# A change to a kernel

A Trainium2 kernel in Tile for eight cores. Each change is traced through the code before it is run; then its result is given, and at the end why.

## The inputs

From the reference program:

~~~python
D_MODEL = 2048
BATCH = 1
SEQ = 512
DEPTH = 2
N_MIXERS = 2
NORM_EPS = 1e-6
ATT_HEADS = 16
ATT_HEAD_DIM = 128
ATT_WIDTH = ATT_HEADS * ATT_HEAD_DIM
IDX_HEADS = 16
IDX_HEAD_DIM = 64
TOPK_MAX = 256
Q_BLOCK = 128
A_IN = 4 * ATT_WIDTH + IDX_HEADS * IDX_HEAD_DIM + IDX_HEAD_DIM + IDX_HEADS
REL_BUCKETS = 32
REL_MAX_DIST = 128
SSM_EXPAND = 2
SSM_INNER = SSM_EXPAND * D_MODEL
SSM_HEAD_DIM = 64
SSM_HEADS = SSM_INNER // SSM_HEAD_DIM
SSM_GROUPS = 8
SSM_STATE = 128
SSM_CONV = 4
SSM_CHUNK = 128
SSM_CONV_CH = SSM_INNER + 2 * SSM_GROUPS * SSM_STATE
B_IN = SSM_INNER + SSM_CONV_CH + SSM_HEADS
N_A_LAYERS = (DEPTH + N_MIXERS - 1) // N_MIXERS
N_B_LAYERS = DEPTH // N_MIXERS
kernel_name = "hybrid_dsa_ssd_interleaved"
_drawn_inputs = setup_float32
def setup_float32(seed: int = 0) -> dict:
    key = jax.random.key(0)
    ks = jax.random.split(key, 16)
    f32 = jnp.float32
    x = jax.random.normal(ks[0], (BATCH, SEQ, D_MODEL), f32)
    norm_w = 1.0 + 0.02 * jax.random.normal(ks[1], (DEPTH, D_MODEL), f32)
    a_w_in = jax.random.normal(ks[2], (N_A_LAYERS, D_MODEL, A_IN), f32) * D_MODEL ** -0.5
    a_w_out = jax.random.normal(ks[3], (N_A_LAYERS, ATT_WIDTH, D_MODEL), f32) * ATT_WIDTH ** -0.5
    rel_bias = 0.5 * jax.random.normal(ks[4], (REL_BUCKETS, ATT_HEADS), f32)
    b_w_in = jax.random.normal(ks[5], (N_B_LAYERS, D_MODEL, B_IN), f32) * D_MODEL ** -0.5
    b_conv_w = jax.random.normal(ks[6], (N_B_LAYERS, SSM_CONV, SSM_CONV_CH), f32) * SSM_CONV ** -0.5
    b_conv_b = 0.01 * jax.random.normal(ks[7], (N_B_LAYERS, SSM_CONV_CH), f32)
    dt0 = jnp.exp(jax.random.uniform(ks[8], (N_B_LAYERS, SSM_HEADS), f32,
                                     math.log(1e-3), math.log(1e-1)))
    b_dt_bias = dt0 + jnp.log(-jnp.expm1(-dt0))
    b_a_log = jnp.log(jax.random.uniform(ks[9], (N_B_LAYERS, SSM_HEADS), f32, 1.0, 16.0))
    b_d = 1.0 + 0.1 * jax.random.normal(ks[10], (N_B_LAYERS, SSM_HEADS), f32)
    b_norm_w = 1.0 + 0.02 * jax.random.normal(ks[11], (N_B_LAYERS, SSM_INNER), f32)
    b_w_out = jax.random.normal(ks[12], (N_B_LAYERS, SSM_INNER, D_MODEL), f32) * SSM_INNER ** -0.5
    final_norm_w = 1.0 + 0.02 * jax.random.normal(ks[13], (D_MODEL,), f32)
    return {"x": x, "norm_w": norm_w, "a_w_in": a_w_in, "a_w_out": a_w_out, "rel_bias": rel_bias,
            "b_w_in": b_w_in, "b_conv_w": b_conv_w, "b_conv_b": b_conv_b, "b_dt_bias": b_dt_bias,
            "b_a_log": b_a_log, "b_d": b_d, "b_norm_w": b_norm_w, "b_w_out": b_w_out,
            "final_norm_w": final_norm_w}
def setup_float32(seed=0):
    import zlib
    import numpy as np
    out = dict(_drawn_inputs(seed))
    spreads = {}
    factors = {'b_conv_b': 5.589, 'b_norm_w': 4.043, 'final_norm_w': 2.774}
    for name, (base, spread) in spreads.items():
        noise = np.random.default_rng([zlib.crc32(name.encode()), seed]).standard_normal(out[name].shape)
        drawn = base * np.exp(spread * noise) if base else spread * noise
        out[name] = __import__('jax').numpy.asarray(drawn.astype(out[name].dtype))
    for name, factor in factors.items():
        out[name] = (out[name] * factor).astype(out[name].dtype)
    return out
def setup_inputs():
    return {k: jnp.asarray(v).astype(jnp.bfloat16) for k, v in setup_float32(0).items()}
~~~

## The kernel

This version passes the check below. Parts that the changes do not touch are left out, as marked.

~~~python
import math
import numpy as np
import ml_dtypes
from concourse import mybir
import concourse.bass as bass
BF = mybir.dt.bfloat16
F32 = mybir.dt.float32
AF = mybir.ActivationFunctionType
ALU = mybir.AluOpType
AX = mybir.AxisListType
NEG = -1e30
EPS = 1e-6
D = 2048
# ... lines 14 to 25 left out
class _InOrder:
    def __init__(self, tc, engine):
        self._tc, self._engine, self._last = tc, engine, None
    def __getattr__(self, name):
        fn = getattr(self._engine, name)
        return lambda *args, **kw: self.chain(fn(*args, **kw))
    def chain(self, ins):
        if self._last is not None:
            self._tc.add_manual_dep(
                ins.ins, self._last,
                mybir.DependencyInfo(mybir.DependencyClass.NoSync, mybir.DependencyReason.DATA),
                reason="program order")
        self._last = ins.ins.name
        return ins
def _tables():
    bf = ml_dtypes.bfloat16
    eye = np.eye(128, dtype=np.float32)
    triu = np.triu(np.ones((128, 128), np.float32))
    q = np.arange(128)[:, None] % 64
    delta = (q == np.arange(64)[None, :]).astype(np.float32)
# ... lines 46 to 49 left out
    onehot = np.zeros((33, 640), np.float32)
    onehot[np.where(n >= 0, bucket, 32), np.arange(640)] = 1.0
    cb = np.concatenate([eye, triu, delta], axis=1).astype(bf)
    row = np.arange(128)[:, None]
    half, i, p = row // 64, row % 64 // 16, row % 16
    u = np.arange(368)[None, :]
    causal = np.where(half * 256 + u <= 128 * i + p + 112, 0.0, NEG).astype(np.float32)
    return cb, onehot.astype(bf), eye, causal
def kernel(tc, ins, outs):
    nc = tc.nc
    G = [list(range(8))]
# ... lines 61 to 66 stand in the diff
    eye_d = nc.inline_tensor(eye_np, name="tab_eye")
    cau_d = nc.inline_tensor(causal_np, name="tab_causal")
    skew_d = nc.dram_tensor("skew_scratch", [2, 128 * 640], BF)
    x_d = ins["x"][0]
    awi = ins["a_w_in"][0]
    bwi = ins["b_w_in"][0]
    def after(ins_from, trig):
        tc.add_manual_dep(
            ins_from.ins, trig.ins.name,
            mybir.DependencyInfo(mybir.DependencyClass.Sync, mybir.DependencyReason.DATA),
            reason="load behind an exchange")
    from contextlib import ExitStack
    st = ExitStack()
    with st:
        P = st.enter_context(tc.sbuf_pool(name="keep", bufs=1))
        PS = st.enter_context(tc.psum_pool(name="psum", bufs=1))
        def acc(name):
            return PS.tile([128, 512], F32, name=name, tag="acc", bufs=4)
        def sm(name):
            return PS.tile([128, 512], F32, name=name, tag="sm", bufs=2)
        def tp(name):
            return PS.tile([128, 1024], BF, name=name, tag="tp", bufs=2)
        def keep(shape, dt, name, bufs=1, tag=None):
            return P.tile(shape, dt, name=name, tag=tag or name, bufs=bufs)
        pa_cm = tc.sbuf_pool(name="phase_a", bufs=1)
        A = pa_cm.__enter__()
        px_cm = tc.sbuf_pool(name="phase_x", bufs=1)
        X = px_cm.__enter__()
        def at(shape, dt, name, tag=None, bufs=1):
            return A.tile(shape, dt, name=name, tag=tag or name, bufs=bufs)
        def xt_(shape, dt, name, tag=None, bufs=1):
            return X.tile(shape, dt, name=name, tag=tag or name, bufs=bufs)
        iq_all = at([128, 8, 64], BF, "iq_all")
        ik_all = at([128, 8, 64], BF, "ik_all")
        mask_all = at([128, 4, 2, 256], BF, "mask_all")
        oA = [keep([128, 8, 258], BF, f"oA{i}") for i in range(4)]
# ... lines 103 to 136 stand in the diff
        vb = at([128, 16 + 256 + 4], BF, "vb")
        onesf = keep([128, 128], F32, "onesf")
        GP.memset(onesf[:], 1.0)
        oneb = keep([128, 128], BF, "oneb")
        nc.vector.memset(oneb[:], 1.0)
        mhalf = keep([128, 4], F32, "mhalf")
        GP.memset(mhalf[:], -0.5)
        def rsqrt_cols(ss, n, width, name):
            t = P.tile([128, 4], F32, name=name + "_m", tag="rs_m", bufs=4)
            GP.tensor_scalar(t[:, 0:n], ss, 1.0 / width, EPS, op0=ALU.mult, op1=ALU.add)
            r = P.tile([128, 4], F32, name=name, tag="rs_r", bufs=16)
            GP.tensor_tensor(out=r[:, 0:n], in0=t[:, 0:n], in1=mhalf[:, 0:n], op=ALU.pow)
            return r
# ... lines 150 to 157 stand in the diff
        for _ in range(10):
            PE.matmul(wps[:].rearrange("p (a b) -> p a b", a=4), lhsT=oneb[:], rhs=oneb[:].unsqueeze(1).to_broadcast([128, 4, 128]), start=True, stop=True)
        Th = at([128, 2, 512], BF, "Th")
        skews = []
        for h in range(2):
            vr = xt_([128, 640], BF, f"vr{h}")
            p1, p2 = acc("vr1"), sm("vr2")
            lw = relb[:, h:h + 1].to_broadcast([33, 128])
            PE.matmul(p1[:], lhsT=lw, rhs=onehot[:, 0:512], start=True, stop=True)
            PE.matmul(p2[:, 0:128], lhsT=lw, rhs=onehot[:, 512:640], start=True, stop=True)
            nc.scalar.activation(vr[:, 0:512], p1[:], AF.Copy)
            nc.scalar.activation(vr[:, 512:640], p2[:, 0:128], AF.Copy)
            skews.append(vr)
        nwp = tp("nwp")
        PE.transpose(nwp[:, 0:16], nw_r[:], idb[0:16, 0:16])
        nw0 = at([128, 16], F32, "nw0")
        nc.vector.tensor_copy(nw0[:], nwp[:, 0:16])
        xT = at([128, 16, 512], BF, "xT")
        ss0 = at([128, 4], F32, "ss0")
        for j in range(4):
            for hf in range(2):
                t = PS.tile([128, 1024], BF, name="xtp", tag="acc", bufs=4)
                for k8 in range(8):
                    k = hf * 8 + k8
                    PE.transpose(t[:, k8 * 128:(k8 + 1) * 128], x_n[j][:, k * 128:(k + 1) * 128], idb)
                js = slice(j * 128, (j + 1) * 128)
                nc.vector.tensor_tensor(
                    out=xT[:, hf * 8:hf * 8 + 5, js], in0=t[:, 0:640].rearrange("p (k t) -> p k t", k=5),
# ... lines 186 to 194 left out
        def send(dst, src, sem, wait=True, **kw):
            inc = cc.remote_dma_broadcast_einops(dst, src, remote_sem=cc.sems[sem], **kw)
            GP.chain(cc.last_trigger)
            if wait:
                cc.wait_inc(cc.sems[sem], inc, acquire=[dst])
            return cc.last_trigger
        st_cc = tc.collective(replica_groups=G, sems=11,
                              shared_outs=[iq_all[:], ik_all[:], mask_all[:]] + [t[:] for t in oA] + [t[:] for t in hA])
        cc = st_cc.__enter__()
        ps = acc("iq_ps")
        for k in range(16):
            PE.matmul(ps[:], lhsT=w_iq[:, k, :], rhs=xT[:, k, :], start=k == 0, stop=k == 15)
        xown = at([128, 16, 2, 4, 16], BF, "xown")
        for e in range(2):
            nc.vector.tensor_copy(xown[:, :, e], xT[:].rearrange("p k (i s t) -> p k i (s t)", i=4, s=8)[:, :, :, bass.ds(pid_v * 16, 16)])
        iqs = at([128, 8, 4, 16], BF, "iqs")
        nc.vector.tensor_copy(iqs[:].rearrange("q s i p -> q i s p"), ps[:].rearrange("q (i s p) -> q i s p", i=4, s=8))
        ps = sm("ik_ps")
        for k in range(16):
            PE.matmul(ps[:, 0:64], lhsT=w_ik[:, k].rearrange("p e c -> p (e c)"), rhs=xown[:, k, 0].rearrange("p i t -> p (i t)"), start=k == 0, stop=k == 15)
        iks = at([128, 64], BF, "iks")
        nc.vector.tensor_copy(iks[:], ps[:, 0:64])
        send(iq_all[:], iqs[:].rearrange("q s i p -> q s (i p)"), 0, rearrange="R q S f -> S q R f")
        trig_iq = send(ik_all[:], iks[:], 10, repeat="R p f -> S p R f")
        ps = sm("iw_ps")
        for k in range(16):
            PE.matmul(ps[:, 0:16], lhsT=xown[:, k].rearrange("p e i t -> p (e i t)"), rhs=w_iw[:, k, :], start=k == 0, stop=k == 15)
        iw = at([128, 8], F32, "iw")
        iwv = ps[:, 0:16].rearrange("q (r e) -> q r e", e=2)
        nc.vector.tensor_copy(iw[0:64, :], iwv[0:64, :, 0])
        nc.vector.tensor_copy(iw[64:128, :], iwv[64:128, :, 1])
        wd = at([128, 8, 64], BF, "wd")
        nc.vector.tensor_tensor(out=wd[:], in0=delta.unsqueeze(1).to_broadcast([128, 8, 64]),
# ... lines 228 to 267 stand in the diff
        def yt(shape, dt, name, tag=None, bufs=1):
            return Y.tile(shape, dt, name=name, tag=tag or name, bufs=bufs)
        rs0 = rsqrt_cols(ss0[:], 4, D, "rs0")
        def proj(w, c, name):
            ps = acc(name)
            for k in range(16):
                PE.matmul(ps[:], lhsT=w[:, k, c * 128:(c + 1) * 128], rhs=xT[:, k, :], start=k == 0, stop=k == 15)
            return ps
        qT = at([128, 2, 512], BF, "qT")
        kT = at([128, 2, 512], BF, "kT")
# ... lines 278 to 296 stand in the diff
        nc.vector.tensor_copy(ikT[:].rearrange("p (i r t) -> p r i t", i=4, r=8), ik_all[:].rearrange("p r (i t) -> p r i t", i=4))
        rel = [yt([128, 512], BF, f"rel{r}", tag="rel", bufs=4) for r in range(8)]
        sc_ps = sm("sc_ps")
        def combine(r):
            for hf in range(2):
                PE.matmul(sc_ps[hf * 64:hf * 64 + 64, 0:256], lhsT=wd[:, r, :], rhs=rel[r][:, hf * 256:hf * 256 + 256], start=r == 0, stop=r == 7)
        for r in range(8):
# ... lines 304 to 316 stand in the diff
        tcol = tp("tcol")
        for c in range(6):
            PE.transpose(tcol[:, c * 8:(c + 1) * 8], rw[:, c * 128:(c + 1) * 128], idb[0:8, 0:8])
        cols = keep([128, 6, 8], F32, "cols")
        nc.scalar.activation(cols[:], tcol[:, 0:48].rearrange("p (c r) -> p c r", c=6), AF.Copy)
        vf = keep([128, 16 + 256 + 4], F32, "vf")
        nc.scalar.activation(vf[:], vb[:], AF.Copy)
        dtb, fnw, dcol = vf[:, 0:8], vf[:, 16:272], vf[:, 272:276]
        arow = keep([128, 8], F32, "arow")
        nc.scalar.activation(arow[:], vf[:, 8:16], AF.Exp)
        nc.scalar.activation(arow[:], arow[:], AF.Copy, scale=-1.0)
        La = yt([64, 128], F32, "La")
# ... lines 329 to 334 stand in the diff
                src_ = score if r == 0 else work
                nc.vector.max(m8[:], src_[:])
                if r < 15:
# ... lines 338 to 343 stand in the diff
        scaled(qT[:, 0, :], proj(w_q, 0, "q_ps"), 128 ** -0.5)
        rounds(9, 14)
        scaled(qT[:, 1, :], proj(w_q, 1, "q_ps"), 128 ** -0.5)
        rounds(14, 16)
        cand = yt([64, 132], F32, "cand")
        Lav, Lbv = La[:].rearrange("p (r e) -> p e r", e=8), Lb[:].rearrange("p (r e) -> p e r", e=8)
        for e in range(8):
# ... lines 351 to 353 left out
        thr = yt([128, 1], F32, "thr")
        nc.vector.tensor_reduce(out=thr[0:64, :], in_=cand[:, 0:129], axis=AX.X, op=ALU.max)
        nc.vector.tensor_copy(thr[64:128, :], thr[0:64, :])
        msk = yt([128, 256], BF, "msk")
        nc.vector.tensor_scalar(msk[:], score[:], thr[:], NEG, op0=ALU.is_lt, op1=ALU.mult)
        inc = 0
        for hf in range(2):
            inc += cc.remote_dma_broadcast_einops(mask_all[:, :, hf, :], msk[hf * 64:hf * 64 + 64, :], remote_sem=cc.sems[1],
                                                  repeat="R (i p) f -> S (R p) i f", sizes={"i": 4, "p": 16})
# ... lines 363 to 379 stand in the diff
                PE.matmul(ps[:, 0:256], lhsT=xT[:, k, j * 128:(j + 1) * 128], rhs=w_v[:, k, :], start=k == 0, stop=k == 15)
            nc.scalar.activation(v_n[:, j, :], ps[:, 0:256], AF.Copy, scale=rs0[:, j:j + 1])
        def gproj(j):
            ps = acc("g_ps")
            js = slice(j * 128, (j + 1) * 128)
            for c in range(2):
                for k in range(16):
                    PE.matmul(ps[:, c * 128:(c + 1) * 128], lhsT=w_g[:, k, c * 128:(c + 1) * 128], rhs=xT[:, k, js], start=k == 0, stop=k == 15)
            gh = yt([128, 2, 128], F32, "gh", bufs=2)
            th = yt([128, 2, 128], F32, "gth", bufs=2)
            nc.vector.scalar_tensor_tensor(gh[:], ps[:, 0:256].rearrange("p (c t) -> p c t", c=2), 0.5,
                                           rrow[:, js].unsqueeze(1).to_broadcast([128, 2, 128]), op0=ALU.mult, op1=ALU.mult)
            nc.scalar.activation(th[:], gh[:], AF.Tanh)
            nc.vector.scalar_tensor_tensor(sg[:, :, js], th[:], 1.0, gh[:], op0=ALU.add, op1=ALU.mult)
        pns = {}
        def logits(i):
            W = (i + 1) * 128
            ts = slice(i * 128, (i + 1) * 128)
            for h in range(2):
                lg = acc("lg")
                PE.matmul(lg[:, 0:W], lhsT=qT[:, h, ts], rhs=kT[:, h, 0:W], start=True, stop=False)
                PE.matmul(lg[:, 0:W], lhsT=idb, rhs=Th[:, h, 512 - W:512], start=False, stop=i == 0)
                if i:
                    PE.matmul(lg[:, 0:W], lhsT=idb, rhs=mask_all[:, i].rearrange("p h f -> p (h f)")[:, 0:W], start=False, stop=True)
                mx = keep([128, 1], F32, f"mx{i}{h}", tag="mx", bufs=4)
                nc.vector.tensor_reduce(out=mx[:], in_=lg[:, 0:W], axis=AX.X, op=ALU.max, negate=True)
                pr = keep([128, 512], BF, f"pr{i}{h}", tag="pr", bufs=2)
                sm_ = keep([128, 1], F32, f"sme{i}{h}", tag="sme", bufs=4)
# ... lines 408 to 434 left out
        def wout(i):
            ps = acc("wo_ps")
# ... lines 437 to 445 left out
            sq = P.tile([128, 256], BF, name=f"wsq{i}", tag="wsq", bufs=2)
# ... lines 447 to 450 left out
        def wout_fin(i):
            hp, sq, xb = wos[i]
# ... lines 453 to 457 left out
            xt = tp("xbt")
            for j in range(2):
                PE.transpose(xt[:, j * 128:(j + 1) * 128], xb[:, j * 128:(j + 1) * 128], idb)
            nc.scalar.activation(xnat[i][:], xt[:, 0:256], AF.Copy)
# ... lines 462 to 466 left out
        wBz = wB("wBz", pid * 512, 512, trig_o)
# ... lines 468 to 473 left out
        trig_h = cc.last_trigger
# ... lines 475 to 479 left out
        gproj(3)
        logits(3)
        py_cm.__exit__(None, None, None)
        pa_cm.__exit__(None, None, None)
        Bp = st.enter_context(tc.sbuf_pool(name="phase_b", bufs=1, reuse_waits="tile"))
        def bt(shape, dt, name, bufs=2, tag=None):
# ... lines 486 to 492 stand in the diff
        sd = bt([128, 8, 64], F32, "sd", 1)
        T = [dict() for _ in range(4)]
        def gathered_rs(buf, f, width, name):
            s = bt([128, 4], F32, name + "_s", 1)
            nc.vector.tensor_reduce(out=s[:, 0:1], in_=buf[:, :, f:f + 2], axis=AX.XY, op=ALU.add)
            return rsqrt_cols(s[:, 0:1], 1, width, name)
        def group(i, specs, name, mid=None):
            ps = acc(name)
            for c, (w, c0) in enumerate(specs):
                if c == 2 and mid is not None:
                    mid()
                for k in range(16):
# ... lines 505 to 511 stand in the diff
            if i == 0:
                GP.memset(xc[:, :, 0:3], 0.0)
            else:
                GP.tensor_copy(xc[:, :, 0:3], T[i - 1]["xc"][:, :, 128:131])
            pd = sm("dt_ps")
            for k in range(16):
                PE.matmul(pd[:, 0:8], lhsT=hA[i][:, k // 2, (k % 2) * 128:(k % 2 + 1) * 128], rhs=wBd[:, k, :], start=k == 0, stop=k == 15)
            rp = sm("rb_ps")
            row_of(rp[:, 0:128], rs[:, 0:1], f"dg1_{i}")
            rb = t["rb"] = bt([128, 128], F32, "rb")
            nc.scalar.activation(rb[:], rp[:, 0:128], AF.Copy)
            d0 = bt([128, 8], F32, "d0")
            nc.vector.scalar_tensor_tensor(d0[:], pd[:, 0:8], rs[:, 0:1], dtb, op0=ALU.mult, op1=ALU.add)
            dt = t["dt"] = bt([128, 8], F32, "dt")
            nc.scalar.activation(dt[:], d0[:], AF.Softplus)
            dA = bt([128, 8], F32, "dA")
            nc.vector.tensor_tensor(out=dA[:], in0=dt[:], in1=arow[:], op=ALU.mult)
            hi = t["hi"] = bt([128, 8], BF, "hi")
# ... lines 530 to 535 stand in the diff
        def projxx(i):
            xc, rb = T[i]["xc"], T[i]["rb"]
            pg = group(i, [(wBx, c * 128) for c in range(4)], "x_ps")
            nc.vector.tensor_tensor(out=xc[:, 0:4, 3:131], in0=pg[:].rearrange("p (c t) -> p c t", c=4),
                                    in1=rb[:].unsqueeze(1).to_broadcast([128, 4, 128]), op=ALU.mult)
        def projz(i, mid=None):
            t = T[i]
            pg = group(i, [(wBz, c * 128) for c in range(4)], "z_ps", mid)
            zz = bt([128, 4, 128], F32, "zz", 1)
            nc.vector.scalar_tensor_tensor(zz[:], pg[:].rearrange("p (c t) -> p c t", c=4), 0.5,
                                           t["rb"][:].unsqueeze(1).to_broadcast([128, 4, 128]), op0=ALU.mult, op1=ALU.mult)
            thz = bt([128, 4, 128], F32, "thz", tag="thc")
            nc.scalar.activation(thz[:], zz[:], AF.Tanh)
            sz = t["sz"] = bt([128, 4, 128], BF, "sz")
            nc.vector.scalar_tensor_tensor(sz[:], thz[:], 1.0, zz[:], op0=ALU.add, op1=ALU.mult)
        def conv(i):
            t = T[i]
            xc, hi, lo = t["xc"], t["hi"], t["lo"]
            pc = sm("acs_ps")
            PE.matmul(pc[:, 0:8], lhsT=triu, rhs=hi[:], start=True, stop=False)
# ... lines 556 to 562 stand in the diff
                for q, c in enumerate(cs):
                    o_ = ps[:, q * 128:(q + 1) * 128]
                    PE.matmul(o_, lhsT=dcv[:, c, 4, :], rhs=oneb[:], start=True, stop=False)
                    for k in range(4):
                        PE.matmul(o_, lhsT=dcv[:, c, k, :], rhs=xc[:, c, k:k + 128], start=False, stop=k == 3)
                thc = bt([128, 4, 128], F32, "thc")
                pv_ = ps[:, 0:n * 128].rearrange("p (c t) -> p c t", c=n)
                nc.scalar.activation(thc[:, 0:n, :], pv_, AF.Tanh)
                nc.vector.scalar_tensor_tensor(xs[:, cs[0]:cs[-1] + 1, :], thc[:, 0:n, :], 1.0, pv_, op0=ALU.add, op1=ALU.mult)
            E = t["E"] = bt([128, 8, 128], BF, "E", 1)
            Eo = t["Eo"] = bt([128, 8, 128], BF, "Eo", 1)
            cd = t["cd"] = bt([128, 8], F32, "cd")
            for q in range(2):
                R = acc("R_ps")
                for hh in range(4):
                    h = q * 4 + hh
                    o_ = R[:, hh * 128:(hh + 1) * 128]
                    PE.matmul(o_, lhsT=hi[:, h:h + 1].to_broadcast([128, 128]), rhs=triu, start=True, stop=False)
                    PE.matmul(o_, lhsT=lo[:, h:h + 1].to_broadcast([128, 128]), rhs=triu, start=False, stop=True)
                Rv = R[:].rearrange("p (h t) -> p h t", h=4)
# ... lines 583 to 585 left out
                arg = bt([128, 4, 128], F32, "arg", tag="thc")
                nc.vector.tensor_tensor(out=arg[:], in0=Rv, in1=mneg[:].unsqueeze(1).to_broadcast([128, 4, 128]), op=ALU.add)
                for hh in range(4):
                    h = q * 4 + hh
                    nc.scalar.activation(E[:, h, :], arg[:, hh, :], AF.Exp, bias=nacs[:, h:h + 1])
        def turn(i):
            t = T[i]
            xs = t["xs"]
# ... lines 594 to 600 stand in the diff
            PE.matmul(pcb[:, 0:128], lhsT=xs[:, 4, :], rhs=xs[:, 5, :], start=True, stop=True)
            cbm = t["cbm"] = bt([128, 128], BF, "cbm")
            nc.scalar.activation(cbm[:], pcb[:, 0:128], AF.Copy)
        def ssd(i):
            t = T[i]
            xs, E, Eo, xtp, xt, cbm = t["xs"], t["E"], t["Eo"], t["xtp"], t["xt"], t["cbm"]
            Gm = bt([128, 8, 128], BF, "Gm", 1)
            nc.vector.tensor_tensor(out=Gm[:], in0=E[:], in1=cbm[:].unsqueeze(1).to_broadcast([128, 8, 128]), op=ALU.mult)
            if i:
                Ch = bt([128, 8, 128], BF, "Ch", 1)
                nc.vector.tensor_tensor(out=Ch[:], in0=Eo[:], in1=xs[:, 5, :].unsqueeze(1).to_broadcast([128, 8, 128]), op=ALU.mult)
                stb = T[i - 1]["stb"]
            y = acc("y_ps")
            for c in range(4):
                PE.matmul(y[:, c * 128:(c + 1) * 128], lhsT=dsk[:, c, :], rhs=xs[:, c, :], start=c == 0, stop=False)
            for h in range(8):
                o_ = y[(h % 2) * 64:(h % 2 + 1) * 64, (h // 2) * 128:(h // 2 + 1) * 128]
                PE.matmul(o_, lhsT=xt[:, h, :], rhs=Gm[:, h, :], start=False, stop=i == 0 and h > 5)
# ... lines 619 to 630 stand in the diff
                xd = bt([128, 8, 64], BF, "xd", 1)
                GP.tensor_tensor(out=xd[:], in0=xt[:], in1=E[:, :, 127].unsqueeze(2).to_broadcast([128, 8, 64]), op=ALU.mult)
                S = sm("S_ps")
                PE.matmul(S[:], lhsT=Bn[:], rhs=xd[:].rearrange("p h c -> p (h c)"), start=True, stop=True)
                Sv = S[:].rearrange("p (h c) -> p h c", h=8)
                if i == 0:
                    nc.vector.tensor_copy(state[:], Sv)
                else:
                    GP.tensor_tensor(out=sd[:], in0=state[:], in1=t["cd"][:].unsqueeze(2).to_broadcast([128, 8, 64]), op=ALU.mult)
                    nc.vector.tensor_tensor(out=state[:], in0=Sv, in1=sd[:], op=ALU.add)
                stb = t["stb"] = bt([128, 8, 64], BF, "stb")
                nc.scalar.activation(stb[:], state[:], AF.Copy)
        def ssd_fin(i):
            sq, up = T[i]["sq"], T[i]["up"]
            s1 = sm("uss_ps")
# ... lines 646 to 658 stand in the diff
            x2 = bt([128, 256], F32, "x2", 1)
            nc.vector.scalar_tensor_tensor(x2[:], ps[:, 0:256], rs[:, 0:1], xnat[i][:], op0=ALU.mult, op1=ALU.add)
            fp = bt([128, 258], BF, "fp")
            ssf = bt([128, 1], F32, "ssf")
            sqo = bt([128, 256], BF, "sqo", 1)
            nc.scalar.activation(sqo[:], x2[:], AF.Square, accum_out=ssf[:])
            nc.vector.tensor_tensor(out=fp[:, 0:256], in0=x2[:], in1=fnw, op=ALU.mult)
            put_sum(fp, 256, ssf[:])
# ... lines 667 to 681 stand in the diff
        projxx(0)
        pvt(3)
        projz(0, lambda: pv(3))
        wout(2)
# ... lines 686 to 696 stand in the diff
        for i in range(1, 4):
# ... lines 698 to 703 stand in the diff
                projx(i + 1)
                projxx(i + 1)
                ssd(i)
            else:
                out_mm(2, 0, 20)
                turn(3)
                ssd(3)
# ... lines 711 to 720 left out
        st_cc.__exit__(None, None, None)
~~~

## The check

Each version is built for the chip and then run in the instruction-level simulator with its race detector on. The run must end, and the outputs must be finite and agree with the reference within bounds. A version can fail by a data race, a semaphore race, a deadlock, NaN or inf, wrong values, a read of memory that it has not written, or a refusal by the build. The simulator fills memory that was never written with NaN and refuses most reads of bytes that still belong to an earlier tile. Tile gives a tile its slot at its first write; tiles of one tag take their slots in the order in which the code first writes them, while other ready work may be reordered; a deadlock over slots is found when the kernel is built.

## Change 1, to the kernel above

~~~diff
--- before.py
+++ after.py
@@ -61,6 +61,7 @@
     PE = _InOrder(tc, nc.tensor)
     AC = _InOrder(tc, nc.scalar)
     GP = _InOrder(tc, nc.gpsimd)
+    SP = _InOrder(tc, nc.sync)
     cb_np, oh_np, eye_np, causal_np = _tables()
     cb_d = nc.inline_tensor(cb_np, name="tab_cb")
     oh_d = nc.inline_tensor(oh_np, name="tab_oh")
@@ -103,34 +104,35 @@
         hA = [keep([128, 8, 258], BF, f"hA{i}") for i in range(4)]
         x_n = [xt_([128, 2048], BF, f"x_n{j}") for j in range(4)]
         cb = keep([128, 320], BF, "cb")
-        nc.sync.dma_start(out=cb[:], in_=cb_d[:, :])
+        SP.dma_start(out=cb[:], in_=cb_d[:, :])
+        idb, triu, delta = cb[:, 0:128], cb[:, 128:256], cb[:, 256:320]
+        SP.dma_start(out=x_n[0][:], in_=x_d[0:128, :])
         relb = xt_([33, 2], BF, "relb")
         nc.vector.memset(relb[:], NEG)
-        nc.sync.dma_start(out=relb[0:32, :], in_=ins["rel_bias"][:, :])
+        SP.dma_start(out=relb[0:32, :], in_=ins["rel_bias"][:, :])
         onehot = xt_([33, 640], BF, "onehot")
-        nc.sync.dma_start(out=onehot[:], in_=oh_d[:, :])
+        SP.dma_start(out=onehot[:], in_=oh_d[:, :])
         nw_r = xt_([16, 128], BF, "nw_r")
-        nc.sync.dma_start(out=nw_r[:], in_=ins["norm_w"][0].rearrange("(k p) -> k p", p=128))
-        for j in range(4):
-            nc.sync.dma_start(out=x_n[j][:], in_=x_d[j * 128:(j + 1) * 128, :])
-        idb, triu, delta = cb[:, 0:128], cb[:, 128:256], cb[:, 256:320]
+        SP.dma_start(out=nw_r[:], in_=ins["norm_w"][0].rearrange("(k p) -> k p", p=128))
+        for j in range(1, 4):
+            SP.dma_start(out=x_n[j][:], in_=x_d[j * 128:(j + 1) * 128, :])
         pid = nc.sync.partition_id()
         pid_v = nc.vector.partition_id()
         w_iq = xt_([128, 16, 128], BF, "w_iq")
-        nc.sync.dma_start(out=w_iq[:], in_=awi[:, bass.ds(pid * 128 + 8192, 128)].rearrange("(k p) c -> p k c", p=128))
+        SP.dma_start(out=w_iq[:], in_=awi[:, bass.ds(pid * 128 + 8192, 128)].rearrange("(k p) c -> p k c", p=128))
         w_ik = at([128, 16, 2, 64], BF, "w_ik")
-        nc.sync.dma_start(out=w_ik[:, :, 0, :], in_=awi[:, 9216:9280].rearrange("(k p) c -> p k c", p=128))
+        SP.dma_start(out=w_ik[:, :, 0, :], in_=awi[:, 9216:9280].rearrange("(k p) c -> p k c", p=128))
         w_iw = at([128, 16, 16], BF, "w_iw")
-        nc.sync.dma_start(out=w_iw[:], in_=awi[:, 9280:9296].rearrange("(k p) c -> p k c", p=128))
-        idf = keep([128, 128], F32, "idf")
-        nc.sync.dma_start(out=idf[:], in_=eye_d[:, :])
-        cau = at([128, 368], F32, "cau")
-        nc.sync.dma_start(out=cau[:], in_=cau_d[:, :])
+        SP.dma_start(out=w_iw[:], in_=awi[:, 9280:9296].rearrange("(k p) c -> p k c", p=128))
         def wA(name, sec):
             t = at([128, 16, 256], BF, name, tag="wA", bufs=3)
-            d = nc.sync.dma_start(out=t[:], in_=awi[:, bass.ds(pid * 256 + sec * 2048, 256)].rearrange("(k p) c -> p k c", p=128))
+            d = SP.dma_start(out=t[:], in_=awi[:, bass.ds(pid * 256 + sec * 2048, 256)].rearrange("(k p) c -> p k c", p=128))
             return t, d
         w_k, _ = wA("w_k", 1)
+        idf = keep([128, 128], F32, "idf")
+        SP.dma_start(out=idf[:], in_=eye_d[:, :])
+        cau = at([128, 368], F32, "cau")
+        SP.dma_start(out=cau[:], in_=cau_d[:, :])
         rw = at([8, 768], BF, "rw")
         GP.memset(rw[:], 0.0)
         cw_d, cbias_d = ins["b_conv_w"][0], ins["b_conv_b"]
@@ -150,8 +152,8 @@
         def put_sum(dst, f, src):
             nc.vector.tensor_copy(dst[:, f:f + 1], src)
             nc.vector.tensor_tensor(out=dst[:, f + 1:f + 2], in0=src, in1=dst[:, f:f + 1], op=ALU.subtract)
-        def row_of(ps_slice, col, name, eng=None):
-            dg = P.tile([128, 128], F32, name=name, tag="diag", bufs=2)
+        def row_of(ps_slice, col, name, pool=None):
+            dg = (pool or P).tile([128, 128], F32, name=name, tag="diag", bufs=4 if pool else 2)
             nc.vector.tensor_scalar(dg[:], idf[:], col, None, op0=ALU.mult)
             PE.matmul(ps_slice, lhsT=onesf[:], rhs=dg[:], start=True, stop=True)
         wps = acc("warm_ps")
@@ -228,40 +230,42 @@
                                 in1=iw[:].unsqueeze(2).to_broadcast([128, 8, 64]), op=ALU.mult)
         iqd = at([128, 8, 2, 64], BF, "iqd")
         GP.memset(iqd[:], 0.0)
-        for lo, off, n in ((0, pid * 512, 512), (512, pid * 128 + 4096, 128), (640, pid * 128 + 5120, 128)):
-            nc.sync.dma_start(out=rw[0:4, lo:lo + n], in_=cw_d[:, bass.ds(off, n)])
-            nc.sync.dma_start(out=rw[4:5, lo:lo + n], in_=cbias_d[:, bass.ds(off, n)])
-        nc.sync.dma_start(out=rw[5:6, 0:512], in_=ins["b_norm_w"][:, :])
-        nc.sync.dma_start(out=rw[6:7, 0:256], in_=ins["norm_w"][1:2, bass.ds(pid * 256, 256)])
-        for h in range(2):
-            nc.sync.dma_start(out=skew_d[h].rearrange("(p r) -> p r", r=640), in_=skews[h][:])
         w_q, d = wA("w_q", 0)
         after(d, trig_iq)
+        for lo, off, n in ((0, pid * 512, 512), (512, pid * 128 + 4096, 128), (640, pid * 128 + 5120, 128)):
+            SP.dma_start(out=rw[0:4, lo:lo + n], in_=cw_d[:, bass.ds(off, n)])
+            SP.dma_start(out=rw[4:5, lo:lo + n], in_=cbias_d[:, bass.ds(off, n)])
+        SP.dma_start(out=rw[5:6, 0:512], in_=ins["b_norm_w"][:, :])
+        SP.dma_start(out=rw[6:7, 0:256], in_=ins["norm_w"][1:2, bass.ds(pid * 256, 256)])
         w_v, _ = wA("w_v", 2)
         for h in range(2):
-            nc.sync.dma_start(out=Th[:, h, :], in_=skew_d[h, 127:127 + 639 * 128].rearrange("(p r) -> p r", r=639)[:, 0:512])
+            SP.dma_start(out=skew_d[h].rearrange("(p r) -> p r", r=640), in_=skews[h][:])
         with nc.allow_non_contiguous_dma(reason="small vectors"):
-            nc.sync.dma_start(out=vb[:, 0:8], in_=ins["b_dt_bias"][0:1, :].to_broadcast([128, 8]))
-            nc.sync.dma_start(out=vb[:, 8:16], in_=ins["b_a_log"][0:1, :].to_broadcast([128, 8]))
-            nc.sync.dma_start(out=vb[:, 16:272], in_=ins["final_norm_w"][:].unsqueeze(0).to_broadcast([128, 256]))
+            SP.dma_start(out=vb[:, 0:8], in_=ins["b_dt_bias"][0:1, :].to_broadcast([128, 8]))
+            SP.dma_start(out=vb[:, 8:16], in_=ins["b_a_log"][0:1, :].to_broadcast([128, 8]))
+            SP.dma_start(out=vb[:, 16:272], in_=ins["final_norm_w"][:].unsqueeze(0).to_broadcast([128, 256]))
             for e in range(2):
-                nc.sync.dma_start(out=vb[e * 64:(e + 1) * 64, 272:276],
+                SP.dma_start(out=vb[e * 64:(e + 1) * 64, 272:276],
                                   in_=ins["b_d"][0:1, :].rearrange("o (q e) -> o q e", e=2)[:, :, e].to_broadcast([64, 4]))
+        for h in range(2):
+            SP.dma_start(out=Th[:, h, :], in_=skew_d[h, 127:127 + 639 * 128].rearrange("(p r) -> p r", r=639)[:, 0:512])
         xo = keep([128, 4, 256], BF, "xo")
-        nc.sync.dma_start(out=xo[:], in_=x_d[:, bass.ds(pid * 256, 256)].rearrange("(j p) c -> p j c", p=128))
+        SP.dma_start(out=xo[:], in_=x_d[:, bass.ds(pid * 256, 256)].rearrange("(j p) c -> p j c", p=128))
         def wB(name, off, n, trig=None):
             t = keep([128, 16, n], BF, name)
             half = 8 if n >= 256 else 16
             for k0 in range(0, 16, half):
-                d = nc.sync.dma_start(out=t[:, k0:k0 + half, :], in_=bwi[k0 * 128:(k0 + half) * 128, bass.ds(off, n)].rearrange("(k p) c -> p k c", p=128))
+                d = SP.dma_start(out=t[:, k0:k0 + half, :], in_=bwi[k0 * 128:(k0 + half) * 128, bass.ds(off, n)].rearrange("(k p) c -> p k c", p=128))
                 if trig is not None:
                     after(d, trig)
             return t
         wo = keep([128, 16, 256], BF, "wo")
-        nc.sync.dma_start(out=wo[:], in_=ins["a_w_out"][0].rearrange("(k p) c -> p k c", p=128))
+        SP.dma_start(out=wo[:], in_=ins["a_w_out"][0].rearrange("(k p) c -> p k c", p=128))
+        w_g, _ = wA("w_g", 3)
         wBx = wB("wBx", pid * 512 + 4096, 512)
-        w_g, _ = wA("w_g", 3)
         wBB = wB("wBB", pid * 128 + 8192, 128)
+        wBC = wB("wBC", pid * 128 + 9216, 128)
+        wBd = wB("wBd", pid * 8 + 10240, 8)
         px_cm.__exit__(None, None, None)
         py_cm = tc.sbuf_pool(name="phase_y", bufs=1, reuse_waits="tile")
         Y = py_cm.__enter__()
@@ -278,19 +282,20 @@
         sg = keep([128, 2, 512], BF, "sg")
         v_n = keep([128, 4, 256], BF, "v_n")
         def scaled(dst, ps, scale):
-            tmp = yt([128, 512], F32, "ptmp", bufs=2)
-            nc.scalar.activation(tmp[:], ps[:], AF.Copy, scale=scale)
-            GP.tensor_tensor(out=dst, in0=tmp[:], in1=rrow[:], op=ALU.mult)
-        ps_k0 = proj(w_k, 0, "k_ps")
+            nc.vector.scalar_tensor_tensor(dst, ps[:], scale, rrow[:], op0=ALU.mult, op1=ALU.mult)
+        ps_k0 = acc("k_ps")
+        def k0_step(k):
+            PE.matmul(ps_k0[:], lhsT=w_k[:, k, 0:128], rhs=xT[:, k, :], start=k == 0, stop=k == 15)
+        for k in range(8):
+            k0_step(k)
         rrp = sm("rrp")
         for j in range(4):
-            row_of(rrp[:, j * 128:(j + 1) * 128], rs0[:, j:j + 1], f"dg0_{j}")
+            row_of(rrp[:, j * 128:(j + 1) * 128], rs0[:, j:j + 1], f"dg0_{j}", Y)
         rrow = yt([128, 512], F32, "rrow")
-        nc.scalar.activation(rrow[:], rrp[:], AF.Copy)
+        AC.activation(rrow[:], rrp[:], AF.Copy)
         rrow2 = yt([128, 256], F32, "rrow2")
-        nc.vector.tensor_copy(rrow2[0:64, :], rrp[0:64, 0:256])
-        nc.vector.tensor_copy(rrow2[64:128, :], rrp[64:128, 256:512])
-        scaled(kT[:, 0, :], ps_k0, 1.0)
+        for hf in range(2):
+            AC.activation(rrow2[hf * 64:hf * 64 + 64, :], rrp[hf * 64:hf * 64 + 64, hf * 256:hf * 256 + 256], AF.Copy)
         for e in range(2):
             nc.vector.tensor_copy(iqd[e * 64:(e + 1) * 64, :, e, :], iq_all[e * 64:(e + 1) * 64, :, :])
         ikT = at([128, 512], BF, "ikT")
@@ -304,13 +309,15 @@
             ps = acc("dots")
             PE.matmul(ps[:], lhsT=iqd[:, r].rearrange("p e t -> p (e t)"), rhs=ikT[:], start=True, stop=True)
             if r % 2 == 0:
-                nc.scalar.activation(rel[r][:], ps[:], AF.Relu)
+                AC.activation(rel[r][:], ps[:], AF.Relu)
             else:
                 nc.vector.tensor_scalar(rel[r][:], ps[:], 0.0, None, op0=ALU.max)
+            k0_step(8 + r)
             if r >= 2:
                 combine(r - 2)
         combine(6)
         combine(7)
+        scaled(kT[:, 0, :], ps_k0, 1.0)
         score = yt([128, 256], F32, "score")
         nc.vector.tensor_tensor(out=score[:], in0=sc_ps[:, 0:256], in1=rrow2[:], op=ALU.mult)
         nc.vector.tensor_tensor(out=score[:], in0=score[:], in1=cau[:, bass.ds(112 - pid_v * 16, 256)], op=ALU.add)
@@ -329,6 +336,15 @@
         Lb = yt([64, 136], F32, "Lb")
         GP.memset(Lb[:, 128:136], 3e38)
         work = yt([128, 256], F32, "work")
+        dcv = keep([128, 6, 5, 128], BF, "dcv")
+        dsk = keep([128, 4, 128], BF, "dsk")
+        mneg = keep([128, 128], BF, "mneg")
+        jobs = [lambda: GP.tensor_scalar(mneg[:], triu, 1.0, -NEG, op0=ALU.subtract, op1=ALU.mult)]
+        for c in (4, 5, 0, 1, 2, 3):
+            for k in range(5):
+                jobs.append(lambda c=c, k=k: GP.tensor_scalar(dcv[:, c, k, :], idb, cols[:, c, k:k + 1], 0.5, op0=ALU.mult, op1=ALU.mult))
+        for c in range(4):
+            jobs.append(lambda c=c: GP.tensor_scalar(dsk[:, c, :], idb, dcol[:, c:c + 1], 1.0, op0=ALU.mult, op1=ALU.mult))
         def rounds(r0, r1):
             for r in range(r0, r1):
                 m8 = yt([128, 8], F32, f"m8_{r}", tag="m8", bufs=16)
@@ -338,6 +354,9 @@
                     nc.vector.match_replace(out=work[:], in_to_replace=m8[:], in_values=src_[:], imm_value=-3e38)
                 GP.tensor_copy(La[:, r * 8:r * 8 + 8], m8[0:64, :])
                 GP.tensor_copy(Lb[:, (15 - r) * 8:(16 - r) * 8], m8[64:128, :])
+                for job in jobs[2 * r:2 * r + 2]:
+                    if r < 15:
+                        job()
         rounds(0, 4)
         scaled(kT[:, 1, :], proj(w_k, 1, "k_ps"), 1.0)
         rounds(4, 9)
@@ -363,17 +382,8 @@
             GP.chain(cc.last_trigger)
         trig_m = cc.last_trigger
         cc.wait_inc(cc.sems[1], inc, acquire=[mask_all[:]])
-        dcv = keep([128, 6, 5, 128], BF, "dcv")
-        dsk = keep([128, 4, 128], BF, "dsk")
-        for c in (4, 5, 0, 1, 2, 3):
-            for k in range(5):
-                GP.tensor_scalar(dcv[:, c, k, :], idb, cols[:, c, k:k + 1], 0.5, op0=ALU.mult, op1=ALU.mult)
-        for c in range(4):
-            GP.tensor_scalar(dsk[:, c, :], idb, dcol[:, c:c + 1], 1.0, op0=ALU.mult, op1=ALU.mult)
-        mneg = keep([128, 128], BF, "mneg")
-        GP.tensor_scalar(mneg[:], triu, 1.0, -NEG, op0=ALU.subtract, op1=ALU.mult)
-        wBC = wB("wBC", pid * 128 + 9216, 128, trig_m)
-        wBd = wB("wBd", pid * 8 + 10240, 8, trig_m)
+        for job in jobs[30:]:
+            job()
         def vproj(j):
             ps = acc("v_ps")
             for k in range(16):
@@ -486,7 +496,7 @@
             return Bp.tile(shape, dt, name=name, tag=tag or name, bufs=bufs)
         wob = bt([128, 32, 256], BF, "wob", 1)
         for k0 in range(0, 32, 8):
-            after(nc.sync.dma_start(out=wob[:, k0:k0 + 8, :], in_=ins["b_w_out"][0, k0 * 128:(k0 + 8) * 128, :].rearrange("(k p) c -> p k c", p=128)), trig_h)
+            after(SP.dma_start(out=wob[:, k0:k0 + 8, :], in_=ins["b_w_out"][0, k0 * 128:(k0 + 8) * 128, :].rearrange("(k p) c -> p k c", p=128)), trig_h)
         uA = [bt([128, 8, 514], BF, f"uA{i}", 1) for i in range(4)]
         fA = oA
         state = bt([128, 8, 64], F32, "state", 1)
@@ -505,7 +515,7 @@
                     PE.matmul(ps[:, c * 128:(c + 1) * 128], lhsT=w[:, k, c0:c0 + 128],
                                      rhs=hA[i][:, k // 2, (k % 2) * 128:(k % 2 + 1) * 128], start=k == 0, stop=k == 15)
             return ps
-        def projx(i):
+        def prep(i):
             t = T[i]
             rs = gathered_rs(hA[i], 256, D, f"rs1_{i}")
             xc = t["xc"] = bt([128, 6, 131], BF, "xc")
@@ -530,6 +540,8 @@
             nc.vector.tensor_copy(hi[:], dA[:])
             lo = t["lo"] = bt([128, 8], BF, "lo")
             nc.vector.tensor_tensor(out=lo[:], in0=dA[:], in1=hi[:], op=ALU.subtract)
+        def projx(i):
+            xc, rb = T[i]["xc"], T[i]["rb"]
             pg = group(i, [(wBB, 0), (wBC, 0)], "bc_ps")
             nc.vector.tensor_tensor(out=xc[:, 4:6, 3:131], in0=pg[:, 0:256].rearrange("p (c t) -> p c t", c=2),
                                     in1=rb[:].unsqueeze(1).to_broadcast([128, 2, 128]), op=ALU.mult)
@@ -556,7 +568,7 @@
             PE.matmul(pc[:, 0:8], lhsT=triu, rhs=lo[:], start=False, stop=True)
             nacs = bt([128, 8], F32, "nacs")
             nc.vector.tensor_scalar(nacs[:], pc[:, 0:8], -1.0, None, op0=ALU.mult)
-            xs = t["xs"] = bt([128, 6, 128], BF, "xs")
+            xs = t["xs"] = bt([128, 6, 128], BF, "xs", 1)
             for cs in ((4, 5), (0, 1, 2, 3)):
                 ps = acc("cv_ps")
                 n = len(cs)
@@ -594,7 +606,7 @@
             xtp = t["xtp"] = tp("xs_t")
             for c in range(5):
                 PE.transpose(xtp[:, c * 128:(c + 1) * 128], xs[:, c, :], idb)
-            xt = t["xt"] = bt([128, 8, 64], BF, "xt")
+            xt = t["xt"] = bt([128, 8, 64], BF, "xt", 1)
             nc.vector.tensor_tensor(out=xt[:], in0=xtp[:, 0:512].rearrange("p (h c) -> p h c", h=8),
                                     in1=t["dt"][:].unsqueeze(2).to_broadcast([128, 8, 64]), op=ALU.mult)
             pcb = sm("cb_ps")
@@ -619,12 +631,16 @@
                 if i:
                     PE.matmul(o_, lhsT=stb[:, h, :], rhs=Ch[:, h, :], start=False, stop=h > 5)
             u0 = bt([128, 4, 128], BF, "u0", 1)
-            nc.vector.tensor_tensor(out=u0[:], in0=y[:].rearrange("p (c t) -> p c t", c=4), in1=t["sz"][:], op=ALU.mult)
             sq = t["sq"] = bt([128, 4, 128], BF, "usq", 1)
-            nc.scalar.activation(sq[:], u0[:], AF.Square)
-            up = t["up"] = bt([128, 514], BF, "up")
-            for c in range(4):
-                nc.vector.tensor_scalar(up[:, c * 128:(c + 1) * 128], u0[:, c, :], cols[:, c, 5:6], None, op0=ALU.mult)
+            up = t["up"] = bt([128, 514], BF, "up", 1)
+            yv = y[:].rearrange("p (c t) -> p c t", c=4)
+            for c0, c1 in ((0, 4),) if i < 3 else ((0, 2), (2, 4)):
+                nc.vector.tensor_tensor(out=u0[:, c0:c1], in0=yv[:, c0:c1], in1=t["sz"][:, c0:c1], op=ALU.mult)
+                nc.scalar.activation(sq[:, c0:c1], u0[:, c0:c1], AF.Square)
+                for c in range(c0, c1):
+                    nc.vector.tensor_scalar(up[:, c * 128:(c + 1) * 128], u0[:, c, :], cols[:, c, 5:6], None, op0=ALU.mult)
+                if c1 == 2:
+                    send(uA[i][:, :, 0:256], up[:, 0:256], i, repeat="R p f -> S p R f")
             if i < 3:
                 Bn = bt([128, 128], BF, "Bn")
                 nc.scalar.activation(Bn[:], xtp[:, 512:640], AF.Copy)
@@ -646,13 +662,17 @@
             for c in range(4):
                 PE.matmul(s1[:, 0:1], lhsT=sq[:, c, :], rhs=oneb[:, 0:1], start=c == 0, stop=c == 3)
             put_sum(up, 512, s1[:, 0:1])
-            send(uA[i][:], up[:], i, repeat="R p f -> S p R f")
+            if i < 3:
+                send(uA[i][:], up[:], i, repeat="R p f -> S p R f")
+            else:
+                send(uA[i][:, :, 256:514], up[:, 256:514], 8, repeat="R p f -> S p R f")
         def out_mm(i, k0, k1):
             if k0 == 0:
                 T[i]["ob"] = acc("ob_ps")
             ps = T[i]["ob"]
-            for kt in range(k0, k1):
-                PE.matmul(ps[:, 0:256], lhsT=uA[i][:, kt // 4, (kt % 4) * 128:(kt % 4 + 1) * 128], rhs=wob[:, kt, :], start=kt == 0, stop=kt == 31)
+            for n in range(k0, k1):
+                r, c = n % 16 // 2, n // 16 * 2 + n % 2
+                PE.matmul(ps[:, 0:256], lhsT=uA[i][:, r, c * 128:(c + 1) * 128], rhs=wob[:, r * 4 + c, :], start=n == 0, stop=n == 31)
         def out_b(i):
             rs = gathered_rs(uA[i], 512, 4096, f"rs2_{i}")
             ps = T[i]["ob"]
@@ -667,15 +687,20 @@
             send(fA[i][:], fp[:], 4 + i, repeat="R p f -> S p R f")
         def final(i):
             rs = gathered_rs(fA[i], 256, D, f"rs3_{i}")
-            o = bt([128, 8, 256], BF, "o", 1)
-            a, b = (3, 6) if i == 3 else (0, 8)
-            if a:
-                nc.vector.tensor_scalar(o[:, 0:a, :], fA[i][:, 0:a, 0:256], rs[:, 0:1], None, op0=ALU.mult)
-                GP.tensor_scalar(o[:, b:8, :], fA[i][:, b:8, 0:256], rs[:, 0:1], 1.0, op0=ALU.mult, op1=ALU.mult)
-            nc.scalar.activation(o[:, a:b, :], fA[i][:, a:b, 0:256], AF.Copy, scale=rs[:, 0:1])
-            nc.sync.dma_start(out=outs[0][0, i * 128:(i + 1) * 128, :], in_=o[:].rearrange("p r c -> p (r c)"))
+            o = bt([128, 8, 256], BF, "o")
+            rows = outs[0][0, i * 128:(i + 1) * 128, :].rearrange("t (r c) -> t r c", r=8)
+            if i < 3:
+                nc.scalar.activation(o[:], fA[i][:, :, 0:256], AF.Copy, scale=rs[:, 0:1])
+                SP.dma_start(out=rows, in_=o[:])
+            else:
+                nc.vector.tensor_scalar(o[:, 0:4], fA[i][:, 0:4, 0:256], rs[:, 0:1], None, op0=ALU.mult)
+                SP.dma_start(out=rows[:, 0:4], in_=o[:, 0:4])
+                nc.scalar.activation(o[:, 4:6], fA[i][:, 4:6, 0:256], AF.Copy, scale=rs[:, 0:1])
+                GP.tensor_scalar(o[:, 6:8], fA[i][:, 6:8, 0:256], rs[:, 0:1], 1.0, op0=ALU.mult, op1=ALU.mult)
+                nc.scalar.dma_start(out=rows[:, 4:8], in_=o[:, 4:8])
         wout(1)
         pvt(2)
+        prep(0)
         projx(0)
         wout_fin(1)
         pv(2)
@@ -686,11 +711,12 @@
         conv(0)
         wout_fin(2)
         wout(3)
+        prep(1)
         turn(0)
         projx(1)
         wout_fin(3)
         st_cc.__exit__(None, None, None)
-        st_cc = tc.collective(replica_groups=G, sems=8, shared_outs=[t[:] for t in uA] + [t[:] for t in fA])
+        st_cc = tc.collective(replica_groups=G, sems=9, shared_outs=[t[:] for t in uA] + [t[:] for t in fA])
         cc = st_cc.__enter__()
         projxx(1)
         ssd(0)
@@ -698,6 +724,7 @@
             projz(i, lambda: ssd_fin(i - 1))
             conv(i)
             if i < 3:
+                prep(i + 1)
                 out_mm(i - 1, 0, 32)
                 turn(i)
                 out_b(i - 1)
~~~

### Trace

1. Hunks in order.
 - `SP = _InOrder(tc, nc.sync)`: every sync load is now chained.
 - First loads reordered: x_n[0] early, idf and cau after w_k.
 - `row_of`: optional pool, tag "diag", 4 slots there.
 - w_q, rw, w_v, skew, vb, Th, w_g, wBx, wBB, wBC, wBd reordered; wBC and wBd lose trig_m.
 - `scaled` becomes one VectorE op; k0 matmuls split 8 + 8; rrow and rrow2 go to `AC`.
 - dcv, dsk and mneg writes become a `jobs` list spread over the rounds.
 - wob goes on SP; `projx` splits into `prep` and `projx`.
 - xs, xt, up go 2→1 slots; o goes 1→2.
 - uA[3] is sent in two parts, semaphores 3 and 8; sems=9.
 - out_mm order remapped; final(3) stores in two parts.

2. Can the chained SP queue close a cycle? First trips: cb, x_n[0], relb, onehot, nw_r and the rest have no producers except the relb memset. Middle: `after(d, trig_iq)` holds w_q and all behind it until the index sends. Those sends need xT, w_iq, w_ik and VectorE copies, all loaded ahead of w_q. GP before the sends holds memsets, with no SP-late input printed. The skew stores need vr, made from relb and onehot, loaded first. So nothing ahead of trig_iq needs a load behind it.

3. Tag "wA" has 3 slots: w_k, w_q, w_v fill them and w_g is the fourth, in w_k's slot. w_g therefore waits for `proj(w_k, 1, ...)`, which PE reaches after the dots, the tcol transposes and sc_ps. Those need rw, cau, idf, vb and iq_all, all ahead of w_g on SP. Behind w_g stand wBx, wBB, wBC, wBd, wBz (after trig_o) and wob (after trig_h). Is any of these read before proj(w_k,1)? Their readers are `prep`, `projx`, `projxx`, `projz` and out_mm, all later. Only a Y tile on vr's bytes would wait for the skew reads of vr; the skew stores sit behind w_q and w_v, which need no Y tile. No cycle here.

4. Th is read from skew_d after vb loads now come between. The Trainium skill's DMA page says that one queue does not order a DMA that reads an earlier one's bytes; only the completion semaphore does. The store and the load are both Tile instructions on the tensor skew_d, and the SP edge is NoSync, so the ordering rests on Tile's read-after-write edge on `skew_d[h]`. The chain adds an edge and removes none.

5. k0 split. `ps_k0 = acc("k_ps")`: k=0 has start, k=0..7 go before rrp, k=8+r inside the loop, r=7 gives k=15 with stop. Does another group clear its bits? The dots take other "acc" slots: 4 banks, one for k_ps, three for the dots; dots(3) stands behind combine(0) on PE, which waits for the relu of dots(0). No bank is shared. rel has 4 slots: rel[4] waits for combine(0), issued at r=2. rrp and sc_ps hold the two "sm" slots; rrp's only readers are AC's three copies, which precede Relu(0) in the chain and wait only for the four row_of matmuls already ahead of dots(0). `scaled` reads ps_k0 after k=15, with in0 in PSUM and in1 rrow in SBUF: a legal VectorE form with one PSUM input.

6. rrow2 halves: partitions 0–63 read columns 0–255, 64–127 read 256–511, as the removed copies did. The four diag tiles in Y (4 × 512 = 2048 bytes) replace ptmp (2 × 2048), so Y shrinks. idf is loaded before any row_of and tracked.

7. Jobs count: 1 + 6·5 + 4 = 35. r=0 runs jobs 0,1; r=7 runs 14,15; r=14 runs 28,29; r=15 is excluded by `r < 15`; `jobs[30:]` runs 30..34. None is lost or doubled, and defaults `c=c, k=k` bind. cols and vf are written before rounds(0,4). All operands are SBUF and the ops are the same as before the change, so GpSimd is legal.

8. prep/projx. T[i]["xc"] and T[i]["rb"] are set by prep(i) before projx(i): prep(0) before projx(0), prep(1) before projx(1), prep(2) at i=1, prep(3) at i=2. prep(2) copies xc(1) columns 128..130, written by projx(1) and projxx(1) earlier. xc has two slots: xc(2) takes xc(0)'s, last read by conv(0) and prep(1). rb(2) takes rb(0)'s, last read in projz(0). dt(2) takes dt(0)'s, last read in turn(0) and already read by dA. hi and lo likewise end at conv(0). pd and rp need two "sm" slots; each has its reader inside prep, so they drain. hA[1] is sent by wout_fin(1), hA[2] by wout_fin(2), both ahead of their prep on GP.

9. Single slots. xs(1) is first written in conv(1), after ssd(0), the last reader of xs(0). xt(1) is written in turn(1), after ssd(0). up(1) is written in ssd(1); up(0) is last read by the send in ssd_fin(0), called inside projz(1), earlier. usq already had one slot and follows the same order. No slot wait points forward.

10. The split send. For i=3 the tuple gives (0,2) then (2,4); `c1 == 2` sends up[:, 0:256], both scaled columns written, into uA[3][:, :, 0:256] on semaphore 3. ssd_fin(3) sends 256:514 (258 columns, the sum pair included) on semaphore 8. Can one wait be met by the other send's increments? No: 0–3 uA, 4–7 fA, 8 the tail, nine in all, index 8 valid. Each wait acquires only its own columns. Each core triggers before it waits, so the symmetric cores cannot block each other. The later VectorE writes to up[:, 256:512] miss the bytes in flight.

11. out_mm: n=0..15 gives r=0..7, c=0,1; n=16..31 gives c=2,3. Weight index r·4+c covers 0..31 once, paired with uA column c of row r. start at n=0 and stop at 31 survive the 20 split. Values agree apart from summation order. Lines 711–720 are left out; they call the same functions and are unchanged.

12. final(3): VectorE fills rows 0–3, ScalarE 4–5, GpSimd 6–7; the SP store takes 0–3, the ACT store 4–7. The ACT store waits for both writers through Tile. All eight rows are covered, disjointly.

13. Phase B space: −1536 −1024 −1056 +4096 = +480 bytes. The total cannot be formed from the printed lines; growth is small.

14. No fault follows. The riskiest new access is the remote write into uA[3][:, :, 256:514] beside reads of its first half, closed by disjoint columns and by `send(..., 8, ...)` with its own semaphore. What remains is the 480 bytes and the builder's handling of a sliced shared output, for which mask_all's sliced destination speaks. The forecast is a pass.

Verdict before the run: it passes the check (chance of passing: 83 in 100).

### Result

The version passed the check.

## Why change 1 passed

A near version read memory that it had not written, or went out of bounds:

~~~text
concourse.bass_interp.WorkerFailure: Worker process crashed during simulation: 1 (exit code 1), 2 (exit code 1), 3 (exit code 1), 4 (exit code 1), 5 (exit code 1), 6 (exit code 1), 7 (exit code 1), 8 (exit code 1)
Worker 1 raised RuntimeError: Attempt to read data for sbuf tensor kT_417 (id: 60) accessed memory that's uninitialized
(The other workers' errors are in this exception's `raised`, and on stderr.)
~~~

From that version to this one:

~~~diff
--- before.py
+++ after.py
@@ -318,4 +318,5 @@
         combine(6)
         combine(7)
+        scaled(kT[:, 0, :], ps_k0, 1.0)
         score = yt([128, 256], F32, "score")
         nc.vector.tensor_tensor(out=score[:], in0=sc_ps[:, 0:256], in1=rrow2[:], op=ALU.mult)
~~~

Splitting the first K projection separates the accumulation from the line that delivers it. `k0_step(k)` runs for k = 0 to 7 before `rrp`, and `k0_step(8 + r)` runs once per dots trip, so `stop=k == 15` falls at r = 7. The old early `scaled(kT[:, 0, :], ps_k0, 1.0)` had to go, because half the sum was still missing there. Its replacement stands after `combine(7)`, behind k = 15 and behind the write of `rrow`. Tile's dependency tracking orders the read of `ps_k0` after the last matmul.

That line is the only printed writer of `kT[:, 0, :]`; `scaled(kT[:, 1, :], ...)` fills only the other half. `logits` reads `kT[:, h, 0:W]` for h = 0 and 1. The near version differs only by lacking the line, and its run stopped with kT "uninitialized". The message names no instruction; the reader is likely the h = 0 matmul in `logits`, `rhs=kT[:, h, 0:W]`.

The deciding rule comes from the message and the stated check: most reads of bytes never written are refused, this one of `kT` among them. The code supplies the writer. Behaviour on a chip: not run.

The trace in hindsight. The forecast was right. Step 5 decided it: it counted k = 0 to 15 over both parts and placed `scaled` after the stop. It did not name the readers of `kT[:, 0, :]`, which the near version shows to be the exposed point.

Step 3 is false in "iq_all, all ahead of w_g on SP": `iq_all` is no SP load, but is filled by `send(iq_all[:], ...)`, triggered on GP. The same sentence of the trace counts `cau` and `vb` among the needs of that matmul work, though in the printed code only `score` reads `cau` and only `vf` reads `vb`. Its conclusion survives, since that send precedes the dots in the code.

Step 8 rests on left-out lines of `wout_fin` for the hA sends, and steps 10 and 11 on the left-out end of the kernel. The pass settles step 13's space doubt and step 14's sliced-output doubt for this build and simulator run.

To carry over. When a matmul group is split around other work and its evacuation is moved, check that the evacuation still exists, follows the stop matmul, and writes every slice that a later loop reads, each half of `kT` here.
